# A change to a kernel

A Trainium2 kernel in Tile. Each change is traced through the code before it is run; then its result is given, and at the end why.

## The inputs

From the reference program:

~~~python
D_MODEL = 2048
BATCH = 1
SEQ = 256
DEPTH = 1
GRID_W = 64
CTX_LEN = 256
NORM_EPS = 1e-6
RW_HEADS = 16
RW_HEAD_DIM = 64
RW_WIDTH = RW_HEADS * RW_HEAD_DIM
RW_DECAY_RANK = 96
RW_ICLR_RANK = 96
RW_GATE_RANK = 64
RW_GN_EPS = 64e-5
RW_COLS = 3 * RW_WIDTH + 2 * RW_DECAY_RANK + 2 * RW_ICLR_RANK + RW_GATE_RANK
RW_SPLITS = (RW_WIDTH, 2 * RW_WIDTH, 3 * RW_WIDTH, 3 * RW_WIDTH + 2 * RW_DECAY_RANK,
             3 * RW_WIDTH + 2 * RW_DECAY_RANK + 2 * RW_ICLR_RANK)
GDN_HEADS = 8
GDN_HEAD_DIM = 128
GDN_WIDTH = GDN_HEADS * GDN_HEAD_DIM
GDN_CONV = 5
GDN_CHUNK = 64
GDN_CONV_COLS = 3 * GDN_WIDTH
GDN_AB_COLS = 4 * GDN_HEADS
GATE_COLS = 2 * D_MODEL
IN_SPLITS = (RW_COLS, RW_COLS + GDN_CONV_COLS, RW_COLS + GDN_CONV_COLS + GDN_WIDTH,
             RW_COLS + GDN_CONV_COLS + GDN_WIDTH + GDN_AB_COLS)
N_IN = IN_SPLITS[-1] + GATE_COLS
FFN_HIDDEN = -(-8 * D_MODEL // (3 * 256)) * 256
kernel_name = 'hybrid_rwkv7_gdn_dit_block'
~~~

The reference program's inputs, by name, type and shape:

~~~text
x: float32 [1, 256, 2048]
c: float32 [1, 2048]
ctx: float32 [1, 256, 2048]
c_ctx: float32 [2048]
w_ada: float32 [1, 2048, 12288]
b_ada: float32 [1, 12288]
norm1_w: float32 [1, 2048]
w_in: float32 [1, 2048, 11744]
rw_mu: float32 [1, 3520]
rw_w0: float32 [1, 2, 1024]
rw_w2: float32 [1, 2, 96, 1024]
rw_a0: float32 [1, 2, 1024]
rw_a2: float32 [1, 2, 96, 1024]
rw_g2: float32 [1, 64, 1024]
rw_k_k: float32 [1, 1024]
rw_k_a: float32 [1, 1024]
rw_r_k: float32 [1, 16, 64]
rw_ln_w: float32 [1, 1024]
rw_ln_b: float32 [1, 1024]
gdn_conv_w: float32 [1, 5, 3072]
gdn_a_log: float32 [1, 2, 8]
gdn_dt_bias: float32 [1, 2, 8]
gdn_norm_w: float32 [1, 128]
merge_p_a: float32 [1, 1024, 2048]
merge_p_b: float32 [1, 1024, 2048]
w_out: float32 [1, 2048, 2048]
norm2_w: float32 [1, 2048]
ffn_w_gate_up: float32 [1, 2048, 11264]
ffn_w_down: float32 [1, 5632, 2048]
final_norm_w: float32 [2048]
~~~

## The kernel

This version passes the check below. Parts that the changes do not touch are left out, as marked.

~~~python
import itertools
from contextlib import ExitStack
import numpy as np
import concourse.bacc as bacc
import concourse.bass as bass
import concourse.tile as tile
from concourse import mybir
from concourse.bass_utils import run_bass_kernel_spmd
F32 = mybir.dt.float32
F32R = mybir.dt.float32r
AF = mybir.ActivationFunctionType
ALU = mybir.AluOpType
PSUM = bass.MemoryType.PSUM
DRAM = bass.MemoryType.DRAM
P = 128
D = 2048
KT = D // P
T = 256
HID = 5632
NH = HID // P
NPAIR = 8
# ... lines 22 to 28 stand in the diff
_C = {}
_n = 0
for _name, _w in (("ident", 128), ("bd64", 128), ("rmask", 256),
                  ("low16", 2), ("eye16", 32), ("tri", 256), ("q4", 4), ("q2", 2),
                  ("eps", 1), ("gneps", 1), ("ones", 128), ("aft", 256)):
# ... lines 34 to 37 left out
_P = {}
# ... lines 39 to 45 left out
def const_array():
    c = np.zeros((P, NC_COLS), np.float32)
    def put(name, a):
        lo, hi = _C[name]
        c[:, lo:hi] = np.asarray(a, np.float32).reshape(P, hi - lo)
    i = np.arange(P)
    put("ident", np.eye(P))
    put("ones", np.ones((P, P)))
    put("bd64", (i[:, None] // 64) == (i[None] // 64))
    s, t = (i % 64)[:, None], np.arange(64)[None]
    put("rmask", np.concatenate([t > s, t >= s, t < s, t <= s], 1))
    below = (i // 16 % 2 == 1)[:, None]
    put("low16", np.concatenate([below, ~below], 1))
    same = (i % 16)[:, None] == np.arange(16)[None]
    put("eye16", np.concatenate([same & ~below, same & below], 1))
    u = i[:, None]
    v = i[None]
    put("tri", np.concatenate([u <= v, u >= v], 1))
    put("aft", np.concatenate([u > v, u < v], 1))
    put("q4", (i[:, None] % 4) == np.arange(4)[None])
    put("q2", (i[:, None] % 2) == np.arange(2)[None])
    put("eps", np.full((P, 1), 1e-6))
    put("gneps", np.full((P, 1), 64e-5))
    return c
class Places:
    def __init__(self, pool, arena, *tags):
        self.pool, self.slots, at = pool, {}, 0
        for tag, n, bufs in tags:
            self.slots[tag] = itertools.cycle([arena[:, at + n * i:at + n * i + n] for i in range(bufs)])
            at += n * bufs
    def tile(self, shape, dtype, tag=None, name=None, bufs=1):
        tag = tag or name
        if tag not in self.slots:
            return self.pool.tile(shape, dtype, tag=tag, name=name, bufs=bufs)
# ... lines 80 to 117 stand in the diff
        self.queue, self.free = queue, 0.0
    def __call__(self, out, src, slow=1.0):
        self.queue.dma_start(out, src)
        cost = int(np.prod(out.shape)) * 4 / 360e3 * slow
        self.free = max(self.free, weave.now) + cost
        return self.free + LAT["dma"] - weave.now
class Banks:
    def __init__(self, pool, tag, n):
# ... lines 126 to 214 stand in the diff
    V, S, G, Q = nc.vector, nc.scalar, nc.gpsimd, nc.sync
    E = nc.tensor
# ... lines 217 to 224 stand in the diff
    rpad = ent(tc.tile_pool(name="rpad", bufs=1, side="right")).tile([P, 8], F32, name="rpad")
    pmm = ent(tc.tile_pool(name="pmm", bufs=3, space=PSUM))
    pa = ent(tc.tile_pool(name="pa", bufs=2, space=PSUM))
    pi = ent(tc.tile_pool(name="pi", bufs=1, space=PSUM))
    psq = ent(tc.tile_pool(name="psq", bufs=2, space=PSUM))
# ... lines 230 to 237 left out
    def p_(name, i=None, rows=P):
        lo, hi = _P[name]
        if i is None:
            return PR[:rows, lo:hi]
        return PR[:rows, lo + i:lo + i + 1]
# ... lines 243 to 251 left out
    mmb, pab, pib, psb = Banks(pmm, "mm", 3), Banks(pa, "pa", 2), Banks(pi, "pi", 1), Banks(psq, "s", 2)
    def pst(pool, tag, shape=None):
# ... lines 254 to 260 left out
    V.tensor_scalar(om, mu_all, -1.0, 1.0, ALU.mult, ALU.add)
    for q in range(4):
        V.tensor_scalar_mul(mq[:, :, q], mu_all, c_("q4")[:, q:q + 1])
    for q in range(2):
        V.tensor_scalar_mul(mc[:, :, q], mu_all, c_("q2")[:, q:q + 1])
    omka = cst.tile([P, 8], F32, name="omka")
    V.tensor_scalar(omka, p_("ka"), -1.0, 1.0, ALU.mult, ALU.add)
    scanm = cst.tile([P, 512], mybir.dt.bfloat16, name="scanm")
    V.memset(scanm, 1.0)
    V.memset(scanm.rearrange("p (c t) -> p c t", t=64)[:, :, 0:1], 0.0)
# ... lines 271 to 275 left out
    def load_w(src, M, nk, kchunk=8, ks=0, into=None):
# ... lines 277 to 279 left out
        for k0, k1 in zip([ks] + ends, ends):
            n = k1 - k0
            if into is None:
                raw = wpool[0].tile([P, 8, P], F32, tag="wraw", name="wraw", bufs=wbufs[0])
                hi = wpool[0].tile([P, 8, P], F32R, tag="whi", name="whi", bufs=wbufs[1])
                lo = wpool[0].tile([P, 8, P], F32R, tag="wlo", name="wlo", bufs=wbufs[2])
            else:
                raw = into[2].tile([P, 8, P], F32, tag="wr", name="wr")
                hi, lo = (t[:, k0:k1] for t in into[:2])
# ... lines 289 to 298 left out
    def gemm(ps, wt, X, n, first=True, last=True):
        Xh, Xl = X
        for i, (k, hi, lo) in enumerate(wt):
# ... lines 302 to 304 left out
    def split(hi, lo, src):
# ... lines 306 to 312 left out
        ps = pst(pa, "pa")
# ... lines 314 to 317 left out
        S.activation(r, r, AF.Exp, scale=-0.5)
# ... lines 319 to 329 left out
    with tc.tile_pool(name="p0", bufs=1) as p0, \
# ... lines 331 to 343 left out
        NL = 736
# ... lines 345 to 349 left out
            lws[e] = [wp.tile([P, 8, P], F32, tag="wraw", name="wraw", bufs=3).rearrange("p k m -> p (k m)")[:, :NL]
                      for _ in range(2)]
# ... lines 352 to 360 left out
        ps = pst(pa, "pa")
# ... lines 362 to 366 left out
        rs = p0.tile([P, 2, T], F32, name="rs")
        S.preload_act_table_set(LNEXP)
        S.activation(rs.rearrange("p a t -> p (a t)"), ps, AF.Ln, bias=eps, scale=1.0 / D)
        S.activation(rs, rs, AF.Exp, scale=-0.5)
# ... lines 371 to 377 left out
        def rows_of(e, ps, between):
            rows = p0.tile([P, 2, T], F32, tag="sq", name="rows", bufs=2)[:, 0, 0:P]
# ... lines 380 to 397 left out
        def low_split(e):
            res = []
            for k in range(2):
                pool = p0 if e % 2 else wp
                pair = []
                for t in ("whi", "wlo"):
                    if t == "wlo" and e == k == 0:
                        V.memset(wp.tile([P, 32], F32, tag="wpad", name="wpad", bufs=1), 0.0)
                    pair.append(pool.tile([P, 8, P] if pool is wp else [P, NL], F32R, tag=f"{t}{k}" if pool is p0 else t, name=t,
                                          bufs=1 if pool is p0 else 2))
                hi, lo = pair
                if pool is wp:
                    hi, lo = (t.rearrange("p k m -> p (k m)")[:, :NL] for t in (hi, lo))
# ... lines 411 to 420 left out
        before = None
# ... lines 422 to 443 left out
    def shift(ps, M, j, dst, ctx_part=True):
# ... lines 445 to 448 left out
        def add(o, i, sc):
            return v.scalar_tensor_tensor(o, i, sc, o, ALU.mult, ALU.add)
# ... lines 451 to 463 left out
    def invert(pool, Lt, parts, nu, which, full, fill):
# ... lines 465 to 485 left out
        prod = pool.tile([P, 64], F32, tag="prod", name="prod")
# ... lines 487 to 506 left out
        ps = yield pib
# ... lines 508 to 520 left out
        for i in range(h2):
            for h in range(2):
                for d in range(2):
                    src, dst = 2 * h + d, 2 * h + 1 - d
                    quads.append((i, h, h2 * d + i, slice(32 * src, 32 * src + 32), slice(32 * dst, 32 * dst + 32),
                                  slice(32 * d, 32 * d + 32), slice(32 - 32 * d, 64 - 32 * d)))
        def out(t, d, h, ps, low):
            rows = slice(64 * h + 32 * d, 64 * h + 32 * d + 32) if low else slice(64 * h + 32 - 32 * d, 64 * h + 64 - 32 * d)
            cols = slice(32 - 32 * d, 64 - 32 * d) if low else slice(32 * d, 32 * d + 32)
            return (s.copy if h else v.tensor_copy)(t[rows, us[d], cols],
                                                    ps[rows, 0:32 * h2].rearrange("p (i c) -> p i c", c=32))
        ps = yield pib
        yield [e.matmul(ps[dst, 32 * i:32 * i + 32], Lt(h, u)[cs, cd], T0[src, u, cs], start=True, stop=True)
               for i, h, u, src, dst, cs, cd in quads]
        qo = pool.tile([P, h2, 32], F32, tag="ivo", name="qo")
        yield v.tensor_copy(qo, ps[:, 0:32 * h2].rearrange("p (i c) -> p i c", c=32))
        yield [e.matmul(ps[src, 32 * i:32 * i + 32], qo[dst, i, :], Tx[dst, u, cd], start=True, stop=True)
               for i, h, u, src, dst, cs, cd in quads]
# ... lines 539 to 541 left out
        if full:
            ps = yield pib
            yield [e.matmul(ps[dst, 32 * i:32 * i + 32], Tx[dst, u, cd], qo[dst, i, :], start=True, stop=True)
                   for i, h, u, src, dst, cs, cd in quads]
# ... lines 546 to 559 left out
    V.memset(apad, 0.0)
    arena = arp.tile([P, 8520], F32, name="arena")
    rplaces = (("r", T, 1), ("t1", 512, 1), ("kd0", 512, 1), ("kd1", 512, 1), ("sg", 512, 1),
               ("ic", 512, 2), ("ei", 520, 1), ("LT", 1024, 2), ("XT", 512, 1), ("prod", 64, 1),
               ("ivo", 256, 1), ("iv0", 1024, 1), ("v", 512, 1), ("gt", T, 1))
    rk_ctx = ExitStack()
    rs = rk_ctx.enter_context(tc.tile_pool(name="rs", bufs=1, reuse_waits="tile"))
# ... lines 567 to 569 left out
    rs = Places(rs, arena, *rplaces)
    half = (slice(0, 64), slice(64, 128))
    pr = [{} for _ in range(NPAIR)]
    def turn(src, g0, ng, put):
        ps = yield pab
        yield [e.transpose(ps[:, P * g:P * g + P], src[:, P * (g0 + g):P * (g0 + g) + P], ident) for g in range(ng)]
        for j in range(2):
            yield [put(j, i, ps[half[i], 0:P * ng].rearrange("p (g k) -> p g k", k=P)[:, :, 64 * j:64 * j + 64])
                   for i in range(2)]
        weave.release(pab)
    for b in (pib, mmb, psb, psb, mmb, pab):
        b.free.pop()
    pr[0]["kps"], pr[0]["rps"] = low[4], low[5]
    sgd = rs.tile([64, T], F32, tag="sgd", name="sgd")
    def lowrank_out(p, j, ps, so):
        yield s.activation(so, ps, AF.Sigmoid, bias=p_("w0" if j < 2 else "a0", 8 * (j % 2) + p))
        weave.release(psb)
        yield s.dma_start(sgd_[p, :, j], so)
        yield 2.5
        if j == 3:
            weave.ready("lowrank", p)
    def lowrank():
        yield s.preload_act_table_set(SIGM)
        lin = rs.tile([P, 2, 8, 2, 64], F32, tag="KB", name="lin", bufs=2).rearrange("p a b c d -> p (a b c d)")[:96].rearrange("p (j t) -> p j t", j=4)
        raw = rs.tile([P, 4, 64], F32, tag="Y", name="raw").rearrange("p a b -> p (a b)")[:64]
        ab = rs.tile([P, 512], F32, tag="XT", name="ab")[:32]
        for j, b in ((0, pib), (2, psb), (1, mmb), (3, psb)):
            ps = low[j]
            yield from shift(ps, 96, 24 + j, lin[:, j])
            if j < 2:
                yield s.activation(lin[:, j], lin[:, j], AF.Tanh)
                yield s.copy(raw[32 * j:32 * j + 32], ps[96:P, 0:T])
            if j == 2:
                yield s.copy(ab, ps[96:P])
                Q.dma_start(abd.rearrange("b r t -> r b t"), ab.rearrange("r (b t) -> r b t", b=4))
            weave.release(b)
        out = [rs.tile([P, 8, 2, 64], F32, tag=f"VX{i}", name="lo").rearrange("p a b c -> p (a b c)") for i in range(2)]
        out = [t[:, n:n + 512] for t in out for n in (0, 512)]
        for p in range(NPAIR):
            if p == 2:
                yield from shift(raw, 64, 28, sgd, ctx_part=False)
                yield s.activation(sgd, sgd, AF.Sigmoid)
                yield "prepared", 0, 1
                yield s.preload_act_table_set(SIGM)
            if p % 2 == 0:
                w = wp.tile([P, 8, P], F32, tag="wraw", name="wraw", bufs=3)
                yield dq(w[:96], A["lora"][p // 2])
            for j in (0, 2, 1, 3):
                ps = yield psb
                yield e.matmul(ps, w[:96, 4 * (p % 2) + j], lin[:, j], start=True, stop=True)
                weave.add(2, lowrank_out(p, j, ps, out[j]))
    def prepare(p):
        o = pr[p]
        if p:
            yield "kgemm", p
        k = rs.tile([P, 512], F32, tag="k", name="k")
        yield from shift(o["kps"], P, 8 + p, k)
        weave.release(mmb)
        if p:
# ... lines 629 to 632 left out
        weave.ready("rdone", p)
        yield "lowrank", NPAIR - 1 if p else 0
        if p < 2:
            yield s.preload_act_table_set(LNEXP)
        kk = rs.tile([P, 512], F32, tag="kkn", name="kkn")
        yield s.activation(kk, k, AF.Square, scale=p_("kk", p))
        ps = yield pab
        yield e.matmul(ps, bd64, kk, start=True, stop=True)
        inv = rs.tile([P, 512], F32, tag="t1", name="inv")
        yield s.activation(inv, ps, AF.Ln, bias=eps)
        weave.release(pab)
        yield s.activation(inv, inv, AF.Exp, scale=-0.5)
        yield v.scalar_tensor_tensor(kk, k, p_("kk", p), inv, ALU.mult, ALU.mult)
        for d in range(2):
# ... lines 647 to 649 left out
            dq(sg, sgd_[p, :, d, :])
            ic = rs.tile([P, 512], F32, tag="ic", name="ic", bufs=2)
            yield dq(ic, sgd_[p, :, 2 + d, :])
            cs = sg
            ei = rs.tile([P, 8, 65], F32, tag="ei", name="ei")
            if d == 0:
                G.memset(ei[:, :, 0:1], 1.0)
                inc, exc, end = ei[:, :, 1:65], ei[:, :, 0:64], ei[:, :, 64:65]
                yield v.tensor_tensor_scan(cs, scanm, sg, 0.0, ALU.mult, ALU.add)
            else:
                G.memset(ei[:, :, 64:65], 1.0)
                inc, exc, end = ei[:, :, 0:64], ei[:, :, 1:65], ei[:, :, 0:1]
# ... lines 662 to 665 left out
            if not d:
                if p > 1:
                    yield "inverse", p - 2
                if p > 2:
                    yield "scan", p - 3
                o["et"] = et = rs.tile([P, 16], F32, tag="et", name="et", bufs=3)
                o["LT"] = rs.tile([P, 2, 8, 64], F32, tag="LT", name="LT", bufs=2)
            yield v.tensor_copy(et[:, 8 * d:8 * d + 8].unsqueeze(2), end)
            la = o["la", d] = rs.tile([P, 4, 2, P], F32, tag=f"LAl{d}", name="LAl", bufs=3)
            lc = o["lc", d] = rs.tile([P, 4, 2, 64], F32, tag=f"LAc{d}", name="LAc", bufs=3)
            for j, h in enumerate(half):
                yield v.tensor_mul(la[h, :, j, 0:64], c3(kk)[h, 0:4, :], exc[h, 0:4, :])
                yield v.tensor_mul(la[h, :, j, 64:P], c3(r)[h], inc[h, 0:4, :])
                yield v.tensor_mul(lc[h, :, j, :], c3(kk)[h, 4:8, :], exc[h, 4:8, :])
            kd = rs.tile([P, 512], F32, tag=f"kd{d}", name="kd")
            yield v.tensor_scalar(kd, ic, p_("ka", p), omka[:, p:p + 1], ALU.mult, ALU.add)
            yield v.tensor_mul(kd, kd, k)
            if d == 0:
# ... lines 684 to 686 left out
                G.tensor_copy(kb, kd[:, 0:T])
            else:
                G.tensor_add(kb, kb, kd[:, 0:T])
            yield v.scalar_tensor_tensor(ic, ic, -1.0, kk, ALU.mult, ALU.mult)
            yield v.tensor_mul(ic, ic, en)
            yield v.tensor_mul(kd, kd, en)
            o["ic", d], o["kt", d] = ic, kd
            weave.ready("prepared", p, d)
        yield v.scalar_tensor_tensor(kb, kb, p_("rk", p), r, ALU.mult, ALU.mult)
        weave.ready("keys", p)
        if p + 1 < NPAIR:
            weave.add(10 * p + 13, prepare(p + 1))
    def grams(p, d):
        o = pr[p]
        yield "prepared", p, d
# ... lines 702 to 715 stand in the diff
            h = half[1 - j]
# ... lines 717 to 724 stand in the diff
        pw = p2.rearrange("p (c t) -> p c t", t=P)
        for j in range(2):
            h = half[1 - j]
            yield v.tensor_mul(la[h, :, j, :], pw[h], m4(0, P, h))
        weave.release(pab)
# ... lines 730 to 733 left out
        if d == 0:
            if p > 1:
                yield "scan", p - 2
# ... lines 737 to 740 left out
        yield from turn(ic, 0, 4, lambda j, i, w: s.copy(KB[half[j], d, i::2, j, :], w))
        yield from turn(kt, 0, 4, lambda j, i, w: s.copy(KB[half[1 - j], d, i::2, j, :], w))
        weave.ready("grams", p, d)
    def inverse(p):
# ... lines 745 to 750 left out
        _, o["Tt"], _ = yield from invert(rs, lambda h, u: LT[64 * h:64 * h + 64, u // 8, u % 8, :],
                                          lambda h, d: [(0, LT[64 * h:64 * h + 64, d])], 16, p % 2, False, g)
        weave.ready("inverse", p)
    def values(p):
        o = pr[p]
        yield "vgemm", p
        o["v"] = val = rs.tile([P, 512], F32, tag="v", name="v")
        yield from shift(o["vps"], P, 16 + p, val)
        weave.release(mmb)
        yield "keys", p
        bon = o["kb"]
        ps = yield pab
        yield e.matmul(ps[:, :T], bd64, bon, start=True, stop=True)
        yield v.scalar_tensor_tensor(bon, ps[:, :T], 0.5, val[:, 0:T], ALU.mult, ALU.mult)
        weave.release(pab)
        weave.ready("values", p)
    def scan(p):
        o = pr[p]
        yield "values", p
        if p:
            yield "scan", p - 1
        VX = []
        for i, g0 in enumerate((2, 0)):
            vx = rs.tile([P, 8, 2, 64], F32, tag=f"VX{i}", name="VX")
            yield from turn(o["v"], g0, 2, lambda j, i, w: s.copy(
                vx.rearrange("p (d c) s k -> p d c s k", d=2)[half[1 - j], :, i::2, j, :],
                w.unsqueeze(1).to_broadcast([64, 2, 2, 64])))
            VX.append(vx)
        weave.ready("turned", p)
# ... lines 780 to 782 left out
        LAl, LAc, KB, Pm, Tt, et = [o["la", d] for d in range(2)], [o["lc", d] for d in range(2)], o["KB"], o["Pm"], o["Tt"], o["et"]
        Y = rs.tile([P, 4, 64], F32, tag="Y", name="Y")
        for n in range(8):
            m = n % 4
            vx, la = (VX[0], LAc) if n < 4 else (VX[1], LAl)
# ... lines 788 to 790 left out
            dh = [(d, j, h) for d in range(2) for j, h in enumerate(half)]
            ps = yield psb
            ops = []
            for d, j, h in dh:
                w = slice(0, P) if n else half[1 - j]
                ops.append(e.matmul(ps[h, 64 * d:64 * d + 64], la[d][w, cm[d], j, 0:64], vx[w, 4 * d + cm[d], j, :],
                                    start=True, stop=True))
            yield ops
            R1 = rs.tile([P, 2, 64], F32, tag="R1", name="R1")
            yield s.copy(R1.rearrange("p d t -> p (d t)"), ps[:, 0:P])
# ... lines 801 to 803 left out
            ops = []
            if 0 < n < 7:
                for j, h in enumerate(half):
                    ops.append(e.matmul(c3(acc[h, 0:P]), ident[h, h], vx[h, both, j, :], start=True, stop=False))
            if n >= 4:
                for d, j, h in dh:
                    ops.append(e.matmul(acc[h, P + 64 * d:P + 64 * d + 64], vx[:, 4 * d + cm[d], j, :],
                                        la[d][:, cm[d], j, 64:P], start=n == 7 and d == 0, stop=False))
            if ops:
                yield ops
            for j, h in enumerate(half):
                yield s.copy(vx[h, both, j, :], c3(ps[h, P:2 * P]))
            weave.release(psb)
            ops = []
# ... lines 818 to 821 left out
            if n >= 4:
                for d, j, h in dh:
                    ops.append(e.matmul(acc[h, P + 64 * d:P + 64 * d + 64], vx[h, 4 * d + cm[d], j, :], Pm[h, d, cm[d], :],
                                        start=False, stop=d == 1))
            yield ops
            if n < 7:
                c0 = cs_[0]
                end = et[:, c0:9 + cs_[1]:8 + cs_[1] - c0].unsqueeze(2)
                i = (n + 1) % 4
                vx = VX[0] if n < 3 else VX[1]
                for j, h in enumerate(half):
                    yield v.tensor_mul(vx[h, i:8 - i:7 - 2 * i, j, :], c3(acc[h, 0:P]), end[h].to_broadcast([64, 2, 64]))
# ... lines 834 to 840 left out
        weave.ready("scan", p)
        Yf = Y.rearrange("p c t -> p (c t)")
        g2 = rs.tile([P, P], F32, tag="gate", name="g2")[:64]
        Q.dma_start(g2, A["g2"][:, P * p:P * p + P])
        ps = yield pab
        yield e.matmul(ps[:, T:], g2, sgd, start=True, stop=True)
        gate = rs.tile([P, T], F32, tag="y3", name="gate")
        yield s.copy(gate, ps[:, T:])
# ... lines 849 to 855 left out
        yield s.activation(y2, y2, AF.Exp, scale=-0.5)
# ... lines 857 to 861 left out
        weave.ready("out", p)
        if dbg is not None:
            Q.dma_start(dbg["oa"][:, p, :], Yf)
    gts_ = dpool.tile([40, P, T], F32, name="gts_")
    gate_next = iter(range(40))
    def gate_out(pool, j, ps):
        g = pool.tile([P, T], F32, tag="gt", name="gt")
        yield s.copy(g, ps[:, :T])
        weave.release(mmb)
        Q.dma_start(gts_[j], g)
    CG = LAT['cg']
    ring = [wp.tile([P, 8, P], F32R, tag=t, name=t) for _ in range(2) for t in ("whi", "wlo")]
    ring = [(hi[:, k:k + CG], lo[:, k:k + CG]) for hi, lo in (ring[:2], ring[2:]) for k in range(0, 8, CG)]
    def cast(src, i):
        raws = []
        for c in range(2):
            raw = wp.tile([P, 8, P], F32, tag="wraw", name="wraw", bufs=3)
            raws.append((raw, weave.now + dq(raw, src[:, 8 * c:8 * c + 8, :])))
        for c, (raw, at) in enumerate(raws):
            for k in range(0, 8, CG):
                if i:
                    yield "read", i - 1, 8 * c + k
                if k == 0:
                    yield max(0.0, at - weave.now)
                hi, lo = ring[(8 * c + k) // CG]
                yield s.copy(hi, raw[:, k:k + CG])
                yield v.tensor_sub(lo, raw[:, k:k + CG], hi.bitcast(F32))
                casts[i, 8 * c + k] = hi, lo
                weave.ready("cast", i, 8 * c + k)
    casts = {}
    def products():
        todo = []
        for p in range(NPAIR):
            if p:
                todo.append(("k", p, ("rdone", p - 1)))
                todo.append(("r", p, ("prepared", p - 1, 0)))
            if p:
                todo.append(("v", p - 1, ("turned", p - 2) if p > 1 else ("prepared", 0, 0)))
        todo.append(("v", NPAIR - 1, ("turned", NPAIR - 2)))
        for h in range(NGH):
            todo.append(("K", h, ("gram", h - 2) if h > 1 else ("grams", NPAIR - 1, 1)))
            todo += [(w, h, ("feat", h - 1) if h else ("grams", NPAIR - 1, 1)) for w in "VQ"]
        todo += [("g", p, ("prepared", p - 1, 0) if p else None) for p in range(NPAIR) for _ in range(GATES_A[p])]
        todo += [("g", h, ("gram", h)) for h in range(NGH) for _ in range(GATES_B[h])]
        def choose():
            for i, (what, p, need) in enumerate(todo):
                if need is None or weave.done.get(need, 1e9) <= weave.now:
                    return todo.pop(i)[:2]
        def source(what, p):
            return A["w128"][48 + p if what == "g" else 3 * p + "kvr".index(what) if what in "kvr" else 24 + 3 * p + "KVQ".index(what)]
        i, nxt = 0, None
        while todo or nxt:
            if nxt is None:
                nxt = choose()
                if nxt is None:
                    yield 0.5
                    continue
                if nxt[0] == "g":
                    nxt = "g", next(gate_next)
                weave.add(LAT['crank'], cast(source(*nxt), i))
            what, p = nxt
            nxt = choose()
            if nxt is not None:
                if nxt[0] == "g":
                    nxt = "g", next(gate_next)
                weave.add(LAT['crank'], cast(source(*nxt), i + 1))
            ps = yield mmb
            n = 512 if what in "kvKV" else T
            for k in range(KT):
                if k % LAT['cg'] == 0:
                    yield "cast", i, k
                    hi, lo = casts.pop((i, k))
                for j, (w, x) in enumerate(((hi, HX[0]), (hi, HX[1]), (lo, HX[0]))):
                    yield e.matmul(ps[:, :n], w[:, k % CG], x[:, k, :n], start=k + j == 0, stop=k == KT - 1 and j == 2)
                if k % CG == CG - 1:
                    weave.ready("read", i, k - k % CG)
            i += 1
            if what == "g":
                weave.add(150, gate_out(rs, p, ps))
            else:
                (hd if what in "KVQ" else pr)[p][what + "ps"] = ps
                weave.ready(what + "gemm", p)
    gplaces = (("kvq", 1280, 2), ("l2s", 512, 1), ("Ed0", 512, 1), ("Ed1", 512, 1), ("ob", 8 * T, 1),
               ("NW", 1024, 1), ("O", T, 1), ("gy2", T, 1), ("XT", 512, 1), ("prod", 64, 1))
    shared = dict(kta=("LAl0", 1024, 3), LTg=("LAl1", 1024, 3), keg=("ivx", 1024, 2), iv0=("LAc0", 512, 3), ivx=("LAc0", 512, 3),
# ... lines 947 to 951 left out
    class Shared:
        def __init__(self):
            self.arena = Places(None, arena, *gplaces)
        def tile(self, shape, dtype, tag=None, name=None, bufs=1):
            tag = tag or name
            if tag not in shared:
                return self.arena.tile(shape, dtype, tag=tag, name=name)
            own, n, bufs = shared[tag]
            t = rpool.tile(first[own], F32, tag=own, name=name, bufs=bufs)
            if len(first[own]) > 2:
                ax = "abcd"[:len(first[own]) - 1]
                t = t.rearrange(f"p {' '.join(ax)} -> p ({' '.join(ax)})")
            ax = "abcd"[:len(shape) - 1]
            t = t[:, :int(np.prod(shape[1:]))]
            return t.rearrange(f"p ({' '.join(ax)}) -> p {' '.join(ax)}", **dict(zip(ax, shape[1:])))
    gs = Shared()
    hd = [{} for _ in range(NGH)]
# ... lines 969 to 975 left out
    def begin():
        yield "grams", NPAIR - 1, 1
        yield "grams", NPAIR - 1, 0
        yield "keys", NPAIR - 1
# ... lines 980 to 982 left out
        yield dq(sp, abd.rearrange("b r t -> (b r) t"))
        yield s.activation(bet, sp, AF.Sigmoid)
        yield s.activation(sp, sp, AF.Identity, bias=p_("dtb"))
        yield s.preload_act_table_set(LNEXP)
        yield s.activation(t0, sp, AF.Abs)
        yield s.activation(t0, t0, AF.Exp, scale=-1.0)
# ... lines 989 to 1000 left out
        ps = yield pab
# ... lines 1002 to 1042 left out
        ps = yield pab
# ... lines 1044 to 1076 left out
        ps = yield pab
# ... lines 1078 to 1080 left out
        ps = yield pab
# ... lines 1082 to 1165 left out
        ps = yield pib
        yield [f for b in range(4) for f in
               (e.matmul(ps[64:128, 64 * b:64 * b + 64], LT[0:64, b, 64:128], N64(0, b), start=True, stop=True),
                e.matmul(ps[0:64, 64 * b:64 * b + 64], LT[64:128, 4 + b, 0:64], N64(1, 4 + b), start=True, stop=True))]
        q3 = gs.tile([P, 4, 64], F32, tag="XT", name="q3")
        yield v.tensor_copy(q3.rearrange("p b c -> p (b c)"), ps[:, 0:T])
        yield [f for b in range(4) for f in
               (e.matmul(ps[0:64, T + 64 * b:T + 64 * b + 64], q3[64:128, b, :], T64(1, b), start=True, stop=True),
                e.matmul(ps[64:128, T + 64 * b:T + 64 * b + 64], q3[0:64, b, :], T64(0, 4 + b), start=True, stop=True))]
# ... lines 1175 to 1235 left out
        ps = yield psb
# ... lines 1237 to 1239 left out
        yield s.activation(y2, y2, AF.Exp, scale=-0.5)
# ... lines 1241 to 1299 left out
        weave.tensor = e
# ... lines 1301 to 1314 left out
        ps = pst(pmm, "mm")
# ... lines 1316 to 1330 left out
        ps = pst(pmm, "mm")
# ... lines 1332 to 1343 left out
        ps = pst(pmm, "mm")
# ... lines 1345 to 1412 left out
def layouts(x, c, ctx, c_ctx, w_ada, b_ada, norm1_w, w_in, rw_mu, rw_w0, rw_w2, rw_a0, rw_a2,
# ... lines 1414 to 1428 left out
    A = {}
    A["consts"] = const_array()
    prm = np.zeros((P, NP_COLS), f)
    def put(name, a):
        lo, hi = _P[name]
        a = np.asarray(a, f)
        prm[:a.shape[0], lo:hi] = a
# ... lines 1436 to 1452 left out
    for name, a in (("alog", gdn_a_log), ("dtb", gdn_dt_bias)):
        put(name, np.tile(np.pad(np.asarray(a[0], f).reshape(16, 1), ((0, 16), (0, 0))), (4, 1)))
# ... lines 1455 to 1491 left out
    A = {k: nc.dram_tensor(k, a.shape, F32, kind="ExternalInput").ap() for k, a in arrays.items()}
# ... lines 1493 to 1498 left out
~~~

## The check

Each version is built for the chip and then run in the instruction-level simulator with its race detector on. The run must end, and the outputs must be finite and agree with the reference within bounds. A version can fail by a data race, a semaphore race, a deadlock, NaN or inf, wrong values, a read of memory that it has not written, or a refusal by the build. The simulator fills memory that was never written with NaN and refuses most reads of bytes that still belong to an earlier tile. Tile gives a tile its slot at its first write; tiles of one tag take their slots in the order in which the code first writes them, while other ready work may be reordered; a deadlock over slots is found when the kernel is built.

## Change 1, to the kernel above

~~~diff
--- before.py
+++ after.py
@@ -22,7 +22,7 @@
 NGH = 8
 DECAY = 0.6065306597126334
 GATES_A, GATES_B = ((6, 3, 0, 2, 3, 3, 1, 3), (3, 0, 0, 0, 0, 2, 6, 8))
-LAT = dict(dma=2.4, v=1.0, s=1.0, hop=0.5, own=0.13, grp=32, crank=-1, cg=4, turn=0.09)
+LAT = dict(dma=3.1, v=1.0, s=1.0, hop=dict(e=0.215, v=0.135, s=0.15, g=0.1), slack=0.1, own=0.09, grp=32, crank=-1, cg=4, into=0.14, back=0.2, cross=0.14, stay=0.0)
 LNEXP = "natural_log_exp_and_others"
 SIGM = "sigmoid_and_others"
 UNIT = 64 * 64 + 64
@@ -80,38 +80,53 @@
         t = next(self.slots[tag])[:, :int(np.prod(shape[1:]))]
         ax = "abcd"[:len(shape) - 1]
         return t.rearrange(f"p ({' '.join(ax)}) -> p {' '.join(ax)}", **dict(zip(ax, shape[1:])))
-HOP = LAT['hop']
 class Op:
-    def __init__(self, lane, cost, call, split=False):
-        self.lane, self.cost, self.call, self.split = lane, cost, call, split
+    def __init__(self, lane, cost, call, mode=None, base=None):
+        self.lane, self.cost, self.call, self.mode, self.base = lane, cost, call, mode, base
 class Lane:
-    def __init__(self, engine, fixed, each, own):
-        self.engine, self.fixed, self.each, self.own = engine, fixed, each, own
+    def __init__(self, engine, fixed, each, own, hop):
+        self.engine, self.fixed, self.each, self.own, self.hop, self.base = engine, fixed, each, own, hop + LAT["slack"], None
+    def product(self, out, a):
+        n, rows, m = int(np.prod(out.shape[1:])), a[0].shape[0], int(np.prod(a[0].shape[1:]))
+        if a[0].dtype == F32R:
+            return 0.0065 + 0.000443 * n, "full"
+        if rows >= 96 and m == P:
+            return max(0.219, 0.012 + n * 4 / 2400), "full"
+        mode = (rows, m)
+        if rows < 64:
+            return 0.0165, mode
+        if rows == 64:
+            return (0.064 if n > 64 else 0.048) if m < P else 0.02 + n * 4 / 2400, mode
+        return (0.06 if m < 64 else 0.058), mode
+    def cost(self, name, out, a, k):
+        n = int(np.prod(out.shape[1:]))
+        cost = self.fixed + self.each * n
+        aps = sum(isinstance(x, bass.AP) and int(np.prod(x.shape[1:])) == 1 for x in (*a[1:], *k.values()))
+        if name == "tensor_tensor_scan":
+            return 0.0022 * n
+        if name == "scalar_tensor_tensor":
+            return cost + (0.057 if aps else 0.13 if a[1] == -1.0 and n == 512 else 0.02)
+        if name == "tensor_scalar" and aps > 1:
+            return 0.07 + 0.00077 * n
+        if name in ("tensor_scalar_mul", "tensor_scalar") and aps:
+            return cost + 0.057
+        if name == "activation":
+            return cost + 0.03 + (0.08 if aps else 0.0)
+        return cost
     def __getattr__(self, name):
         def op(out, *a, **k):
             if name == "preload_act_table_set":
-                return Op(self, 1.3, lambda: self.engine.preload_act_table_set(out))
+                return Op(self, 1.2, lambda: self.engine.preload_act_table_set(out))
             if name == "dma_start":
                 return Op(self, 0.6 if self.each > 0.002 else 0.06, lambda: self.engine.dma_start(out, *a))
-            n = int(np.prod(out.shape[1:]))
-            split = name == "matmul" and a[0].dtype == F32R
+            mode = base = None
             if name == "transpose" and len(a) == 2:
-                cost = 0.109
-            elif split:
-                cost = 0.0065 + 0.000443 * n
+                cost, mode = 0.109, "full"
             elif name == "matmul":
-                rows, m = a[0].shape[0], out.shape[0]
-                if rows < 64:
-                    cost = 0.009 if n <= 16 else 0.0125
-                elif rows == 64:
-                    cost = max(0.066, 0.027 + 0.0008 * n)
-                elif rows < P or m == P:
-                    cost = 0.0054 + 0.00167 * n
-                else:
-                    cost = 0.107
+                cost, mode = self.product(out, a)
             else:
-                cost = self.fixed + self.each * n
-            return Op(self, cost, lambda: getattr(self.engine, name)(out, *a, **k), split)
+                cost, base = self.cost(name, out, a, k), (out.base_partition if hasattr(out, "base_partition") else 0, out.shape[0])
+            return Op(self, cost, lambda: getattr(self.engine, name)(out, *a, **k), mode, base)
         return op
 class Loads:
     def __init__(self, queue):
@@ -126,89 +141,112 @@
         self.pool, self.tag, self.free = pool, tag, [0.0] * n
     def tile(self):
         return self.pool.tile([P, 512], F32, tag=self.tag, name=self.tag)
+class Piece:
+    def __init__(self, rank, gen, now):
+        self.rank, self.gen, self.end, self.lane, self.seen, self.want = rank, gen, now, None, now, None
+    def at(self, lane):
+        if self.lane is None:
+            return max(self.end, self.seen)
+        return max(self.end + (lane.own if lane is self.lane else self.lane.hop), self.seen)
+    def shown(self):
+        return max(self.end + (self.lane.hop if self.lane else 0.0), self.seen)
 class Weave:
     def __init__(self):
-        self.work, self.free, self.done, self.now, self.split = [], {}, {}, 0.0, True
+        self.work, self.free, self.done, self.now, self.mode, self.cur, self.idle = [], {}, {}, 0.0, "full", None, True
     def add(self, rank, gen, at=None):
-        now = self.now
-        w = [rank, gen, None, now if at is None else at, None, None]
+        now, cur = self.now, self.cur
+        w = Piece(rank, gen, now if at is None else at)
         self.work.append(w)
         self.step(w, None)
-        self.now = now
+        self.now, self.cur = now, cur
     def step(self, w, value):
         while True:
-            self.now = w[3]
+            self.now, self.cur = max(w.end, w.seen), w
             try:
-                x = w[1].send(value)
+                x = w.gen.send(value)
             except StopIteration:
                 self.work.remove(w)
                 return
             value = None
             if isinstance(x, float):
-                w[3] += x
-            w[5] = x if not isinstance(x, Op) else [x]
+                w.seen = max(w.end, w.seen) + x
+            w.want = x if not isinstance(x, Op) else [x]
             if isinstance(x, (Op, list, float)) or not self.there(w):
                 return
             value = self.take(w)
     def there(self, w):
-        x = w[5]
+        x = w.want
         if isinstance(x, tuple) and isinstance(x[0], Banks):
             return len(x[0].free) >= len(x)
         return bool(x.free) if isinstance(x, Banks) else x in self.done
     def take(self, w):
-        x = w[5]
-        w[5] = None
+        x = w.want
+        w.want = None
         if isinstance(x, tuple) and isinstance(x[0], Banks):
-            w[3] = max([w[3]] + [b.free.pop(0) for b in x])
+            w.seen = max([w.seen] + [b.free.pop(0) for b in x])
             return [b.tile() for b in x]
         if isinstance(x, Banks):
-            w[3] = max(w[3], x.free.pop(0))
+            w.seen = max(w.seen, x.free.pop(0))
             return x.tile()
-        w[3] = max(w[3], self.done[x] + HOP)
+        w.seen = max(w.seen, self.done[x])
     def ready(self, *name):
-        self.done[name] = self.now
+        self.done[name] = self.cur.shown()
     def release(self, banks):
-        banks.free.append(self.now)
+        banks.free.append(self.cur.shown())
+    def turn(self, mode):
+        return 0.0 if mode == self.mode else LAT["back"] if mode == "full" else LAT["into"] if self.mode == "full" else LAT["cross"]
     def run(self):
         while self.work:
             for w in list(self.work):
-                if w[5] is not None and not isinstance(w[5], (list, float)) and self.there(w):
+                if w.want is not None and not isinstance(w.want, (list, float)) and self.there(w):
                     self.step(w, self.take(w))
             best = None
             for w in self.work:
-                if isinstance(w[5], float):
-                    key = (w[3], w[0])
+                if isinstance(w.want, float):
+                    key = (w.seen, w.rank)
                     if best is None or key < best[0]:
                         best = (key, w, None)
-                elif isinstance(w[5], list):
-                    lane = w[5][0].lane
-                    at = w[3] + (0.0 if w[4] is None else lane.own if w[4] is lane else HOP)
-                    key = (max(self.free.get(lane, 0.0), at), w[0])
+                elif isinstance(w.want, list):
+                    lane = w.want[0].lane
+                    start = max(self.free.get(lane, 0.0), w.at(lane))
+                    if lane is self.tensor and self.mode != "full" and w.want[0].mode == "full":
+                        start += LAT["stay"]
+                    key = (start, w.rank)
                     if best is None or key < best[0]:
                         best = (key, w, lane)
             if best is None:
-                if any(w[5] is not None and not isinstance(w[5], (list, float)) and self.there(w) for w in self.work):
+                if any(w.want is not None and not isinstance(w.want, (list, float)) and self.there(w) for w in self.work):
                     continue
-                assert not self.work, [w[5] for w in self.work]
+                assert not self.work, [w.want for w in self.work]
                 return
-            (start, _), w, lane = best
+            w, lane = best[1:]
             if lane is None:
-                w[5] = None
-                assert w[3] < 1e5, [x[5] for x in self.work]
+                w.want = None
+                assert w.seen < 1e5, [x.want for x in self.work]
                 self.step(w, None)
                 continue
-            ops, rest, w[4] = w[5], None, lane
+            start = max(self.free.get(lane, 0.0), w.at(lane))
+            ops, rest = w.want, None
+            cost = 0.0
             if lane is self.tensor:
                 ops, rest = ops[:LAT['grp']], ops[LAT['grp']:]
-                if ops[0].split != self.split:
-                    start += LAT["turn"]
-                self.split = ops[0].split
-            w[5] = rest or None
-            got = [o.call() for o in ops]
-            w[3] = self.free[lane] = start + sum(o.cost for o in ops)
-            if rest:
-                w[4] = None
-            else:
+                if self.mode == "full" and ops[0].mode == "full" and start > self.free.get(lane, 0.0) + 0.02:
+                    cost += 0.1
+            w.want = rest or None
+            got = []
+            for o in ops:
+                if lane is self.tensor:
+                    cost += self.turn(o.mode)
+                    self.mode = o.mode
+                elif o.base is not None:
+                    if lane.base not in (None, o.base):
+                        cost += 0.08
+                    lane.base = o.base
+                got.append(o.call())
+                cost += o.cost
+            w.end = self.free[lane] = start + cost
+            w.lane = lane
+            if not rest:
                 self.step(w, got[-1])
 def emit(ctx: ExitStack, tc, A, out, dbg=None):
     nc = tc.nc
@@ -217,8 +255,9 @@
     global weave
     weave = Weave()
     dq = Loads(Q)
-    e, v, s = Lane(E, 0.027, 0.00083, 0.0), Lane(V, 0.07 * LAT["v"], 0.00104 * LAT["v"], LAT["own"]), Lane(S, 0.06 * LAT["s"], 0.00086 * LAT["s"], LAT["own"])
-    g = Lane(G, 0.06, 0.0024, LAT["own"])
+    e, v, s, g = (Lane(x, fixed, each, LAT["own"], LAT["hop"][n]) for x, fixed, each, n in
+                  ((E, 0.0, 0.0, "e"), (V, 0.07, 0.00104, "v"), (S, 0.06, 0.0009, "s"), (G, 0.06, 0.0022, "g")))
+    e.own = 0.0
     ent = ctx.enter_context
     cst = ent(tc.tile_pool(name="cst", bufs=1))
     wp = ent(tc.tile_pool(name="wp", bufs=2))
@@ -702,14 +741,10 @@
         LT, la, lc, ic, kt = o["LT"], o["la", d], o["lc", d], o["ic", d], o["kt", d]
         def m4(a, b, rows):
             return rmask[rows, d, a:b].unsqueeze(1).to_broadcast([64 if rows != slice(0, P) else P, 4, b - a])
-        def four(ops):
-            for o in ops:
-                o.cost *= 0.5
-            return ops
         p1, p2 = yield pab, pab
-        yield four([e.matmul(ps[h if src is ic else half[1 - j], 64 * c:64 * c + 64], src[h, T + 64 * c:T + 64 * c + 64],
+        yield [e.matmul(ps[h if src is ic else half[1 - j], 64 * c:64 * c + 64], src[h, T + 64 * c:T + 64 * c + 64],
                              lc[h, c, j, :], start=True, stop=True)
-                    for c in range(4) for ps, src in ((p1, ic), (p2, kt)) for j, h in enumerate(half)])
+                    for c in range(4) for ps, src in ((p1, ic), (p2, kt)) for j, h in enumerate(half)]
         yield v.tensor_mul(LT[:, d, 4:8, :], c3(p1[:, 0:T]), m4(0, 64, slice(0, P)))
         weave.release(pab)
         for j in range(2):
@@ -717,8 +752,8 @@
             yield v.tensor_mul(lc[h, :, j, :], c3(p2[h, 0:T]), m4(0, 64, h))
         weave.release(pab)
         p1, p2 = yield pab, pab
-        yield four([e.matmul(ps[h if src is ic else half[1 - j], P * c:P * c + P], src[h, 64 * c:64 * c + 64], la[h, c, j, :],
-                             start=True, stop=True) for c in range(4) for ps, src in ((p1, ic), (p2, kt)) for j, h in enumerate(half)])
+        yield [e.matmul(ps[h if src is ic else half[1 - j], P * c:P * c + P], src[h, 64 * c:64 * c + 64], la[h, c, j, :],
+                             start=True, stop=True) for c in range(4) for ps, src in ((p1, ic), (p2, kt)) for j, h in enumerate(half)]
         pv = p1.rearrange("p (c t) -> p c t", t=P)
         yield v.tensor_mul(LT[:, d, 0:4, :], pv[:, :, 0:64], m4(0, 64, slice(0, P)))
         weave.ready("LT", p, d)
~~~

### Trace

1. The diff, hunk by hunk.
 - `LAT`: `hop` becomes a dict; `slack`, `into`, `back`, `cross`, `stay` are added; `dma` and `own` change; `turn` is dropped, and the `v` and `s` factors are no longer used.
 - `Op` carries `mode` and `base`. `Lane` gains `hop`, `base`, `product`, `cost`. `HOP` is deleted.
 - `Piece` replaces the six-entry list. `Weave` is rewritten around `end`, `seen`, `want`, `lane`, and `ready`/`release` stamp `self.cur.shown()`.
 - Lane construction: new numbers, `e.own = 0.0`.
 - `grams`: the `four` wrapper is removed and both matmul lists stay.
 No tile, tag, bank, semaphore, shape or operand index changes. The order in which instructions are emitted can change.

2. Names. Does a printed line still read a dropped key? `LAT["dma"]` in `Loads`, `LAT['grp']`, `LAT['crank']` and `LAT['cg']` all survive. `HOP` was read in `take` and `run`, both rewritten. `self.split` and `LAT["turn"]` went with the old `run`. `Lane.__getattr__` fires only for missing attributes: `engine`, `fixed`, `each`, `own`, `hop` and `base` are set in `__init__`, and `cost` and `product` are class methods whose names no engine call uses. `LAT["hop"][n]` is indexed with "e", "v", "s", "g", all present. Closed by the `__init__` line.

3. Cost functions. `e.matmul(ps, bd64, kk)`: `a[0]` is bd64, rows 128, m 128, n 512, giving 0.865 and "full". `ident[h, h]`: rows 64, m 64, mode (64, 64). `w[:96, ...]`: rows 96, m 128, "full". An F32R weight returns first. For `scalar_tensor_tensor(kk, k, p_("kk", p), inv, ...)`, `aps` is 1, so `a[1] == -1.0` is not evaluated; for `(ic, ic, -1.0, kk)` it compares two floats. `memset(out, 1.0)` has `a[1:]` empty. `preload_act_table_set(LNEXP)` returns before any `.shape`. The Pool lane's `each` is 0.0022, above the 0.002 test. Every branch returns a number or a pair matching `cost, mode`.

4. `base`. Could a comparison fail? `lane.base not in (None, o.base)` compares tuples of a base and a row count. If `base_partition` is a method, the comparison is between bound methods, which is legal and affects cost only. Nothing reaches the emitted instruction.

5. Is `self.cur` None when `ready` or `release` runs? `step` sets `self.cur = w` before each `send`, and `add` restores the caller's piece after stepping the new one. Printed calls sit in generators: `weave.release(psb)` in `lowrank_out`, `weave.release(pab)` in `turn`, `weave.ready("prepared", p, d)` in `prepare`. The set-up uses `b.free.pop()`. Lines near the start of the run are left out, so a call outside a piece cannot be excluded, only not found.

6. Loop of `run`, first trip. A new piece has `end = seen = now` and `lane` None, so `at` returns now. Its op is chosen by `(start, rank)`, `want` becomes None, the call is made, `end` is set and `step` sends the result. Middle trip: a list of 40 would emit 32, keep 8 in `want`, and take them up later with `lane` set. The generator advances only after the rest, and `got[-1]` comes from the last slice as before. Last trip: `StopIteration` removes the piece. `want` was cleared by `take` or by the branch, so no stale want remains.

7. Floats. `yield 0.5` in `products` raises `seen` by 0.5; the branch clears `want` and steps, so `weave.now` advances. `weave.done.get(need, 1e9) <= weave.now` can lag by a hop, which later trips pass. In `cast`, `yield max(0.0, ...)` is a float. No endless loop at fixed time.

8. Bank order. `there` still demands `len(x[0].free) >= len(x)`, and `take` pops before `tile()`. Apart from the banks that start free, a bank is tiled only after an earlier `release` has run in Python, hence after its last accessor was emitted. `p1, p2 = yield pab, pab` takes both of two banks at once, so two holders of one bank cannot block each other. Time stamps affect only the estimated start.

9. Removing `four`. It only multiplied `o.cost`. The lists have 4*2*2 = 16 matmuls each, below grp 32, with the same outputs, `start=True, stop=True`. Same operands and the same order within each list.

10. Slots under a new order. LAl and LAc have bufs=3: prepare(3) takes the slot of pair 0 after `yield "scan", p - 3`. LT has bufs=2 with `yield "inverse", p - 2`. `v`: vgemm p needs `("turned", p - 1)`, which follows both turns. HX casts: ring entries are rewritten only after `yield "read", i - 1, 8 * c + k`. KB: `lin` holds one of two, and grams(1) needs prepared 1, which needs `"lowrank", NPAIR - 1`. These are token gates, independent of costs.

11. A gate that is less clear: `lowrank` holds its four outputs in tags VX0 and VX1 up to pair 7, and scan(0) first writes new VX tiles after `"values", 0`. That needs vgemm 0 (`("prepared", 0, 0)`) and keys 0, not lowrank 7. Could scan(0) come first and leave lowrank writing a displaced tile, a deadlock? After prepared(0,1), pairs 2 to 7 need 24 matmuls of 0.865 (about 21 us of PE) and 24 times about 0.67 + 0.6 on ScalarE (about 30 us). From prepared(0,0), r1 takes about 48*0.12 = 6 us and v0 48*0.233 = 11 us, behind k1 or a gate if one is in progress.

12. Step 11 weighed. The `lowrank_out` pieces have rank 2. If `lowrank` also outranks the products, the GEMMs get about 9 us of PE in its 30 us, plus about 7 us before it, less grams and inverse: near 16 us against 17 or more. scan(0) then still needs the shift, the bonus product and ScalarE turn copies. The margin is thin but favours lowrank. The old model had nearly the same figures here: 0.86 per matmul, about 0.5 + 0.6 on ScalarE, the same F32R cost. The change slightly lengthens the lowrank side through the activation term. The rank of `lowrank` is left out, so this does not close fully.

13. Activation tables. Sigmoids of `lowrank` may now interleave differently with LNEXP work of `prepare`. The Trainium skill, in its ScalarE page, says a function missing from the active set gives wrong results without a fault, but that the compiler back end normally places a load before an activation needing one. Kernel preloads are hints on top of that, and the printed gate `"prepared", 0, 1` remains.

14. Hardware hazards from reordering. Semaphores are derived from the emitted order by the framework, for SBUF, PSUM and the pool-held DRAM tiles. PSUM groups that share a bank (`acc`, `ps`) are issued inside one piece, so their start flags keep their relative order.

15. Weighing. Nothing certain was found. The riskiest access is scan(0)'s first write to VX0 against late `lowrank_out` writes. It is held by timing estimates that barely move, and would show first as a slot deadlock in the build. The rest is token-gated, with `yield "scan", p - 3` as the model line. The forecast is a pass, with deadlock as the main alternative.

Verdict before the run: it passes the check (chance of passing: 72 in 100).

### Result

The version deadlocked.

~~~text
DeadlockException: Deadlock detected!
Tile g2_4796 (needed by I-4797, InstDMACopy from kernel.py::879) is waiting for a slot of tag 'gate' of pool 'rs' (bufs=1); all of that tag's slots are held by g2_3407.
Tile wraw_2435 (needed by I-2436, InstDMACopy from kernel.py::135) is waiting for a slot of tag 'wraw' (without tag= or offset=, a tile's tag is its name) of pool 'wp' (bufs=3); all of that tag's slots are held by wraw_2277, wraw_2279, wraw_2346.
Tile VX_2342 (needed by I-2363, InstTensorCopy from kernel.py::129) is waiting for a slot of tag 'VX0' of pool 'rs' (bufs=1); all of that tag's slots are held by lo_1615.
If the tiles on a line above must be live at the same time, raise bufs= for their tag or give some of them another tag.
  line 1529, in kernel: with tile.TileContext(nc, schedule_with_timeline_sim=True) as tc, ExitStack() as ctx:
~~~

## Trying a fix

Step 11 named this fault. VX_2342, scan(0)'s first turned tile of tag 'VX0' (bufs=1), waits on lo_1615, the `lowrank` output still written later. The wraw and gate lines likely follow. scan needs the token ("lowrank", NPAIR - 1) before `VX`; at that place it also orders `raw` before `Y`.

~~~diff
--- before.py
+++ after.py
@@ -805,4 +805,5 @@
         if p:
             yield "scan", p - 1
+        yield "lowrank", NPAIR - 1
         VX = []
         for i, g0 in enumerate((2, 0)):
~~~

The token is set after pair 7's j == 3 output has been sent and 2.5 more have passed on the model's clock, by which time the equal-ranked earlier outputs are emitted. scan holds no bank at the gate, and lowrank needs nothing from scan, so no cycle of tokens arises. v 1 waits for turned 0 and merely comes later. The risk left is a second slot cycle, in wraw or in left-out lines, that the first one hid; it weighs little. Chance of passing: 85 in 100.

The patched version passed the check.

The run confirms that one token wait in `scan` clears all three waits of the message. It does not show which wraw wait followed from which, and the patched version was not run on a chip. The patch cures the fault for the check and keeps the new cost model whole. It gives up any overlap of `scan(0)` with late `lowrank` outputs. Only the piece of j == 3 sets the token; that the other outputs of pair 7, j == 1 in VX0 among them, are emitted before it still rests on the model's clock and the 2.5, not on a token. No printed token orders the wraw tiles that `lowrank` and `cast` share; the pass shows no fault there.

## Why change 1 failed

The stated slot rule decides the case: with bufs=1 a new tile waits for the last use of the old one, so that use must not depend on work placed behind the new tile's first write. For pair 0, `if p: yield "scan", p - 1` supplied no such order. Before the change only the estimated times of the old cost model kept `lowrank` first.

On a chip. The build stops while the instructions are being ordered, so no program exists and nothing reaches a chip.

The trace in hindsight. Step 11 named the exact conflict and its outcome. Step 12 then let "The margin is thin but favours lowrank" stand in for a gate, and step 15 forecast a pass.

The sum in step 11 omits the weight loads. `yield dq(w[:96], A["lora"][p // 2])` stalls `lowrank` at each even pair: 96*8*128*4/360e3 = 1.09, plus 3.1, about 4.2 us. Pairs 2, 4 and 6 add up to about 12.6 us, less what overlaps outstanding activations, while the comparison in step 12, near 16 us against 17 or more, leaves a margin of only about 1 us.

The ScalarE sum of step 11, reused in step 12, is also wrong. `s.dma_start` costs 0.06, not 0.6, because the lane's `each` of 0.0009 is below the 0.002 test; the same holds for the old 0.00086. The 24 pairs of operations are then about 16.6 us, not 30, and the 21 us of matmuls are the larger sum. The activation is 0.06 + 0.4608 + 0.03 + 0.08 = 0.63, not 0.67. The old cost was 0.50, so 24 of them add about 3.1 us, which step 12 called slight. Raising `dma` from 2.4 to 3.1 also lengthens each load by 0.7, so step 15's estimates "that barely move" move by more than the margin of step 12. The 9 us of spare PE time in step 12 is 30 less 21 and falls with the 30.

Step 10's token gates cover only the tags that it lists. Step 15's "The rest is token-gated" is too broad: `lowrank` and `cast` share wraw, and no printed token orders their allocations of it. The patched version passed with that sharing unchanged, so it was a gap in the argument and not a fault that the run shows.

To carry over. When a change alters the cost model or anything else that decides emission order, check each tag shared by two generators for a token between the last use by one and the first write by the other. If only estimated times separate them, show that the last use depends on nothing placed behind that first write; otherwise treat the slot as unprotected.
